# A change to a kernel

A Trainium2 kernel in raw Bass. Each change is traced through the code before it is run; then its result is given, and at the end why.

## The inputs

From the reference program:

~~~python
D_MODEL = 1024
BATCH = 1
SEQ = 256
DEPTH = 1
CHUNK = 64
D_SSM = D_MODEL // 2
SSM_GROUP = 16
N_GROUPS = D_SSM // SSM_GROUP
STATE = 64
N_HEADS = 8
HEAD_DIM = 64
D_ATTN = N_HEADS * HEAD_DIM
D_IN = D_SSM + 3 * D_ATTN
D_FF = 4 * D_MODEL
Q_BLOCK = 128
EPS = 1e-6
DT_MIN = 1e-3
DT_MAX = 1e-1
DEPTH_2 = 2
MLA_HEADS = 8
MLA_NOPE = 64
MLA_ROPE = 32
MLA_V = 64
MLA_Q_RANK = 256
MLA_KV_RANK = 128
NSA_HEADS = 8
NSA_KV_HEADS = 2
NSA_HPG = NSA_HEADS // NSA_KV_HEADS
NSA_HD = 64
NSA_ROT = NSA_HD // 4
L_CMP = 32
S_CMP = 16
CMP_HIDDEN = 128
L_SLC = 64
N_SEL = 16
WINDOW = 512
ROPE_THETA = 500000.0
D_FF_2 = 2816
ALPHA = (2 * DEPTH_2) ** 0.25
BETA = (8 * DEPTH_2) ** -0.25
LN_EPS = 1e-5
RMS_EPS = 1e-6
NEG = -1e30
BIG = 1e30
SPLITS = (MLA_Q_RANK, MLA_KV_RANK, MLA_ROPE, NSA_HEADS * NSA_HD, 6 * NSA_KV_HEADS * NSA_HD, 3 * NSA_HEADS, D_MODEL, D_MODEL)
D_IN_2 = sum(SPLITS)
_drawn_inputs = setup_inputs
def setup_inputs(seed=0):
    out = dict(first_inputs(seed))
    for name, value in second_inputs(seed + 1).items():
        if name != "x":
            out[name + "_2"] = value
    return out
def setup_inputs(seed=0):
    import zlib
    import numpy as np
    out = dict(_drawn_inputs(seed))
    spreads = {}
    factors = {'norm_mix': 5.144,
     'A_re': 64.0,
     'A_im': 3.159,
     'log_dt': 3.368,
     'B_re': 4.492,
     'B_im': 4.495,
     'C_re': 4.512,
     'C_im': 4.514,
     'b_glu': 8.0,
     'b_gate': 8.0,
     'norm_mlp': 3.25,
     'norm_final': 2.691,
     'q_norm_g_2': 8.0,
     'kv_norm_g_2': 8.0,
     'cmp_pe_k_2': 8.0,
     'cmp_k_w1_2': 3.432,
     'cmp_k_b1_2': 37.444,
     'cmp_k_w2_2': 3.366,
     'cmp_pe_v_2': 6.732,
     'cmp_v_b1_2': 8.0}
    for name, (base, spread) in spreads.items():
        noise = np.random.default_rng([zlib.crc32(name.encode()), seed]).standard_normal(out[name].shape)
        drawn = base * np.exp(spread * noise) if base else spread * noise
        out[name] = __import__('jax').numpy.asarray(drawn.astype(out[name].dtype))
    for name, factor in factors.items():
        out[name] = (out[name] * factor).astype(out[name].dtype)
    return out
~~~

## The kernel

This version passes the check below. Parts that the changes do not touch are left out, as marked.

~~~python
from contextlib import ExitStack
import numpy as np
import concourse.bass as bass
from concourse import mybir
F32 = mybir.dt.float32
F32R = mybir.dt.float32r
BF16 = mybir.dt.bfloat16
ALU = mybir.AluOpType
ACT = mybir.ActivationFunctionType
AX = mybir.AxisListType
P = 128
T = 256
# ... lines 13 to 63 left out
SLABS1 = FF1 // (2 * P)
# ... lines 65 to 87 left out
def plan():
    slabs, used, last = [], [0, 0, 0], [1, 2]
    def oldest():
        return 3 - sum(last)
    def add(what, part, slot=None):
        if slot is None:
            slot = oldest()
        slabs.append((what, part, slot, used[slot]))
# ... lines 96 to 99 left out
    def mark(name):
        where[name] = len(slabs)
# ... lines 102 to 120 left out
    for i in range(1, SLABS1):
        add("ff1", i, s)
        add("ff2", i - 1, d)
    add("ff2", SLABS1 - 1)
# ... lines 125 to 160 left out
    return slabs, where
def hybrid_ssm_attention_kernel(nc, a, out):
    slabs, where = plan()
    for n, (_, _, slot, _u) in enumerate(slabs):
        assert n == 0 or slabs[n - 1][2] != slot
# ... lines 166 to 168 left out
    for what, part, slot, _u in slabs:
        total[slot] += num_loads(what, part)
        loads_so_far.append(total[slot])
    with ExitStack() as ctx:
# ... lines 173 to 176 left out
        banks = ctx.enter_context(nc.psum_tensor("bank", [P, 8, 512], F32))
        bank = [banks[:, i, :] for i in range(8)]
# ... lines 179 to 208 left out
        earlier = sb("earlier", [P, P], BF16)
# ... lines 210 to 257 left out
        up_half_out, up_sum = sem("up_half_out"), sem("up_sum")
# ... lines 259 to 264 left out
        def chain(eng, count, s, ins):
            count[0] += 1
            ins.then_inc(s, 1)
            eng.wait_ge(s, count[0])
# ... lines 269 to 334 left out
        def sp_slab(sp, n, part=None, more=0):
            what, p0, slot, u = slabs[n]
            part = p0 if part is None else part
            if not (isinstance(more, int) and u + more == 0):
                sp.wait_ge(split[slot], more + u)
            for dst, src in slab_loads(what, part, slot):
                sp.dma_start(dst, src).then_inc(raw_full[slot], 16)
        def slab_pieces(buf, n, halves):
            what, part, slot, _u = slabs[n]
# ... lines 344 to 349 left out
        def act_round(act, n, more=0):
            what, part, slot, u = slabs[n]
            act.wait_ge(raw_full[slot], more * 16 + 16 * loads_so_far[n])
            if not (isinstance(more, int) and u + more == 0):
                act.wait_ge(used[slot], more + u)
# ... lines 355 to 357 left out
        def dve_split(dve, n, more=0):
            what, part, slot, u = slabs[n]
            dve.wait_ge(rounded[slot], more + u + 1)
# ... lines 361 to 363 left out
        def act_round_half(act, n, j):
            _w, _p, slot, u = slabs[n]
# ... lines 366 to 372 left out
        def dve_split_quarter(dve, n, j):
            _w, _p, slot, u = slabs[n]
# ... lines 375 to 381 left out
        def pe_slab(pe, n, more=0):
            slot, u = slabs[n][2:]
            pe.wait_ge(split[slot], more + u + 1)
# ... lines 385 to 404 left out
            for tt in range(NTT):
                pe.wait_ge(seeded, 2 * (j - 1) + tt + 1)
                for half in range(2):
                    mm = rows_part(pe, slot, b0, xh, xl, k0, tt, half)
            mm.then_inc(used[slot], 1)
        def rows_two(pe, b0, j, wait_a, wait_b):
            slot_a, *a = wait_a()
            for half in range(2):
                rows_part(pe, slot_a, b0, *a, 0, half)
            slot_b, *b = wait_b()
            for half in range(2):
                rows_part(pe, slot_b, b0, *b, 0, half).then_inc(tok_half, 1)
            for half in range(2):
                mm = rows_part(pe, slot_a, b0, *a, 1, half)
            mm.then_inc(used[slot_a], 1)
            rows_part(pe, slot_b, b0, *b, 1, 0).then_inc(tok_half, 1)
            if j < J_LAST:
                turn_half(pe, j, 0)
            rows_part(pe, slot_b, b0, *b, 1, 1).then_inc(used[slot_b], 1)
        def ffn_pe(pe, n0, iters, has_up, ih0, j):
            per = 3 if has_up else 2
            def up_half(n, more, b, by_tile=False):
                slot = pe_slab(pe, n, more)
                def upper(f, k):
                    return pe.matmul(two(bank[b + f]), slab_view(wh, slot, KD, WCOLS)[:, k, f * P:(f + 1) * P],
                                     u_parts[:, k, :, :], start=k == 0, stop=False, skip_group_check=True)
                def lower(f, k):
                    return pe.matmul(bank[b + f][:, 0:T], slab_view(wl, slot, KD, WCOLS)[:, k, f * P:(f + 1) * P], uh[:, k, :],
                                     start=False, stop=k == KD - 1, skip_group_check=True)
                for f in range(2):
                    for k in range(KD):
                        upper(f, k)
                    for k in range(KD):
                        mm = lower(f, k)
                    if by_tile and f == 0:
                        mm.then_inc(tile_done, 1)
                mm.then_inc(used[slot], 1)
            def first_gate(n, b):
                slot = pe_slab(pe, n)
                w, v = slab_view(wh, slot, KD, WCOLS), slab_view(wl, slot, KD, WCOLS)
                for tt in range(NTT):
                    c = slice(tt * P, (tt + 1) * P)
                    if tt == 1:
                        turn_half(pe, j - 1, 1)
                    for k in range(KD):
                        if k % 4 == 0:
                            pe.wait_ge(norm_out, parts_count(j - 1, tt, k // 4))
                        for f in range(2):
                            pe.matmul(two(bank[b + f])[:, :, c], w[:, k, f * P:(f + 1) * P], u_parts[:, k, :, c],
                                      start=tt + k == 0, stop=False, skip_group_check=True)
                            mm = pe.matmul(bank[b + f][:, c], v[:, k, f * P:(f + 1) * P], uh[:, k, c], start=False,
                                           stop=k == KD - 1, skip_group_check=True)
                mm.then_inc(used[slot], 1)
            def gate(n, more=0, i=None, b=4):
                if i is not None:
                    pe.wait_ge(gate_sum, i + ih0)
                up_half(n, more, b)
            def down(n, i, more=0):
                slot = pe_slab(pe, n, more)
                pe.wait_ge(hid_ready, i + ih0 + 1)
                rows_pe(pe, slot, 0, hh, hl, 0, j)
            def last_hidden(n, i, xh, xl):
                slot = pe_slab(pe, n)
                pe.wait_ge(hid_ready, i + ih0 + 1)
                return slot, xh, xl, 0
            if not has_up:
                pe.wait_ge(res_copy_act, 2)
            first_gate(n0, 4)
            if has_up:
                up_half(n0 + 1, 0, 6)
            n1 = n0 + (2 if has_up else 1)
            if not has_up:
                pe.wait_ge(res_copy_act, 4)
                gate(n1, b=6)
                down(n1 + 1, 0)
            with pe.Fori(1 if has_up else 2, iters - 1, 1) as i:
                gate(n1, i - 1, i)
                down(n1 + 1, i - 1, i - 1)
                if has_up:
                    up_half(n1 + 2, i - 1, 6)
# ... lines 485 to 490 stand in the diff
        def ffn_split(eng, do, n0, iters, has_up, epilogue, opening, then=None):
# ... lines 492 to 499 stand in the diff
            def turn(i, more, at):
                step(at, "gate", i, more)
                step(at + 1, "down", i - 1, more)
                if has_up:
                    step(at + 2, "up", i, more)
            opening()
            with eng.Fori(2, iters - 2, 1) as i:
                turn(i, i - 1, n1)
            turn(iters - 2, 0, n1 + per * (iters - 3))
            last = n1 + per * (iters - 2)
            do(eng, last + 2)
            epilogue("gate", last, iters - 1, 0)
            if last + 3 < len(slabs):
                do(eng, last + 3)
            if then is not None:
                then("gate", iters - 1)
            if has_up:
                epilogue("up", last + 1, iters - 1, 0)
                if last + 4 < len(slabs):
                    do(eng, last + 4)
            epilogue("down", last + per - 1, iters - 2, 0)
            epilogue("down", last + per, iters - 1, 0)
        def gated_net(j):
            return 2 * ((j - 3) // 3) + (j - 3) % 3 // 2
        gate_z, up_z = gates[:, 0:2, :], gates[:, 2:4, :]
        def halves(b):
            return [banks[:, b:b + 2, h * T:(h + 1) * T] for h in range(2)]
        def seed(act, j, b0, scale, tt):
            if b0 == 4:
                act.wait_ge(bank_zero, (j - 1) // 3 + 1)
            else:
                act.wait_ge(norm_out, parts_count(j - 1, 1, 1))
            if j == 2:
                act.wait_ge(res_copy_act, 4)
            for half in range(2):
                ins = act.activation(two(bank[b0 + 2 * tt + half]), feats(res_tok[:, tt, :], half), ACT.Copy, scale=scale)
            ins.then_inc(seeded, 1)
        def ffn_act_engine(act, n0, iters, has_up, ih0, j, scale):
            def epilogue(what, n, i, more):
                if what == "down":
                    return
                slot, u = slabs[n][2:]
                if what == "up" and isinstance(i, int) and i == iters - 1:
                    act.wait_ge(tile_done, gated_net(j) + 1)
                    act.copy(up_z[:, 0, :], bank[6][:, T:2 * T]).then_inc(tile_half, 1)
                    act.wait_ge(used[slot], more + u + 1)
                    act.copy(up_z[:, 1, :], bank[7][:, T:2 * T]).then_inc(up_half_out, 1)
                    return
                act.wait_ge(used[slot], more + u + 1)
                if what == "up":
                    act.copy(up_z, halves(6)[1]).then_inc(up_half_out, 1)
                    return
                if not (isinstance(i, int) and i == 0):
                    act.wait_ge(hid_ready, i + ih0)
                b = 6 if isinstance(i, int) and i == 1 and not has_up else 4
                act.copy(gate_z, halves(b)[1]).then_inc(gate_half, 1)
            def silu(what, i):
                if what == "gate" and has_up:
                    act.wait_ge(gate_sum, i + ih0 + 1)
                    act.activation(act_out[:, :, :], gate_z, ACT.Silu).then_inc(ffn_act, 1)
            def opening_gated():
                act_round(act, n0 + 3)
                epilogue("gate", n0, 0, 0)
                act_round(act, n0 + 2)
                silu("gate", 0)
                epilogue("up", n0 + 1, 0, 0)
                seed(act, j, 0, scale, 0)
                act_round(act, n0 + 4)
                epilogue("gate", n0 + 2, 1, 0)
                seed(act, j, 0, scale, 1)
                silu("gate", 1)
                act_round(act, n0 + 5)
                epilogue("up", n0 + 4, 1, 0)
                act_round(act, n0 + 6)
            def opening_plain():
                act_round(act, n0 + 2)
                epilogue("gate", n0, 0, 0)
                for tt in range(NTT):
                    seed(act, j, 0, scale, tt)
                epilogue("gate", n0 + 1, 1, 0)
                act_round(act, n0 + 3)
                act_round(act, n0 + 4)
            ffn_split(act, act_round, n0, iters, has_up, epilogue, opening_gated if has_up else opening_plain, then=silu)
        def ffn_dve_engine(dve, n0, iters, has_up, ih0, j):
            def epilogue(what, n, i, more):
                if what == "gate":
                    dve.wait_ge(gate_half, i + ih0 + 1)
                    b = 6 if isinstance(i, int) and i == 1 and not has_up else 4
                    dve.tensor_tensor(gate_z, gate_z, halves(b)[0], ALU.add).then_inc(gate_sum, 1)
                    if has_up or not (isinstance(i, int) and i in (0, iters - 1)):
                        return
                if has_up and what == "down":
                    return
                if not has_up and what == "down":
                    i = i + 1
                    if isinstance(i, int) and i >= iters - 1:
                        return
                if has_up and isinstance(i, int) and i == iters - 1:
                    link = lambda ins: chain(dve, dve_n, dve_chain, ins)
                    dve.wait_ge(ffn_act, i + (ih0 - SLABS1 + 1))
# ... lines 600 to 604 left out
                    dve.wait_ge(up_half_out, i + (ih0 - SLABS1 + 1))
                    dve.tensor_tensor(up_z[:, 1, :], up_z[:, 1, :], bank[7][:, 0:T], ALU.add).then_inc(up_sum, 1)
                    dve.wait_ge(up_sum, i + (ih0 - SLABS1 + 1))
                    dve.tensor_tensor(hid[:, 1, :], act_out[:, 1, :], up_z[:, 1, :], ALU.mult).then_inc(hid_step, 1)
                    dve.wait_ge(hid_step, 2 * i + (2 * ih0 + 1))
                    dve.tensor_copy(bh[:, 1, :], hid[:, 1, :]).then_inc(hid_step, 1)
                    dve.wait_ge(hid_step, 2 * i + (2 * ih0 + 2))
                    dve.tensor_tensor(bl[:, 1, :], hid[:, 1, :], bh[:, 1, :].bitcast(F32), ALU.subtract).then_inc(hid_ready, 1)
                    return
                if has_up:
                    dve.wait_ge(up_half_out, i + (ih0 - SLABS1 + 1))
                    dve.tensor_tensor(up_z, up_z, halves(6)[0], ALU.add).then_inc(up_sum, 1)
                    dve.wait_ge(up_sum, i + (ih0 - SLABS1 + 1))
                    dve.wait_ge(ffn_act, i + (ih0 - SLABS1 + 1))
                    dve.tensor_tensor(hid[:, :, :], act_out[:, :, :], up_z, ALU.mult).then_inc(hid_step, 1)
                else:
                    if what == "down":
                        slot, u = slabs[n][2:]
                        dve.wait_ge(used[slot], more + u + 1)
                    dve.wait_ge(gate_sum, i + ih0 + 1)
                    dve.scalar_tensor_tensor(out=hid[:, :, :], in0=gate_z, scalar=0.0, in1=gate_z,
                                             op0=ALU.max, op1=ALU.mult).then_inc(hid_step, 1)
                dve.wait_ge(hid_step, 2 * i + (2 * ih0 + 1))
                last = isinstance(i, int) and i == iters - 1
                xh, xl = (bh[:, 0:2, :], bl[:, 0:2, :]) if last else (hh[:, :, :], hl[:, :, :])
                dve.tensor_copy(xh, hid[:, :, :]).then_inc(hid_step, 1)
                dve.wait_ge(hid_step, 2 * i + (2 * ih0 + 2))
# ... lines 632 to 649 left out
            ffn_split(dve, dve_split, n0, iters, has_up, epilogue, opening_gated if has_up else opening_plain)
# ... lines 651 to 668 left out
        LAST_SLAB = [None, where["out1"] + 3, where["ffn1"] + 2 * SLABS1 - 1]
# ... lines 670 to 848 left out
        def used_by(n):
            return slabs[n][2], slabs[n][3] + 1
        def wait_used(eng, n):
            slot, c = used_by(n)
            eng.wait_ge(used[slot], c)
# ... lines 854 to 881 left out
        def lin_quarter(pe, n, b, j):
            slot = slabs[n][2]
# ... lines 884 to 891 left out
        def lin_tokens(pe, n, b, c0, width, c, kt=KD, at=0, xa=uh, xb=ul):
            slot = slabs[n][2]
# ... lines 894 to 921 left out
        def b1_sp(sp):
# ... lines 923 to 943 left out
            with sp.Fori(1, SLABS1, 1) as i:
# ... lines 945 to 948 left out
            sp_slab(sp, n0 + 2 * SLABS1 - 1)
# ... lines 950 to 987 left out
        def start_vectors(eng, names):
            for name in names:
# ... lines 990 to 995 left out
                eng.dma_start(rows_in[r0:r0 + src.shape[0], 0:P], src).then_inc(vec_in, 16)
# ... lines 997 to 1245 left out
        def pe_slab1(pe, g, half=None):
            n, b = N_IN1 + g, 4 + g % 2
            slot = slabs[n][2]
# ... lines 1249 to 1265 left out
        def b1_pe(pe):
# ... lines 1267 to 1364 left out
            ffn_pe(pe, N_FFN1, SLABS1, False, 0, 2)
# ... lines 1366 to 1426 left out
        def b1_act(act):
# ... lines 1428 to 1546 left out
            ffn_act_engine(act, N_FFN1, SLABS1, False, 0, 2, 0.5)
            big_act(act, 2, N_FFN1 + 2 * SLABS1 + 1, 1)
        def b1_dve(dve):
# ... lines 1550 to 1634 left out
            ffn_dve_engine(dve, N_FFN1, SLABS1, False, 0, 2)
            big_dve(dve, 2, True, N_FFN1 + 2 * SLABS1 + 1)
# ... lines 1637 to 1767 left out
        def b2_pe(pe, l):
            nj = BIG[("fa", l)]
            ffn_pe(pe, where[("fa", l)], SLABS2, True, SLABS1 + 2 * l * SLABS2, nj)
            n0 = where[("in2", l)]
            first_tokens(pe, n0, 5, nj)
            for i in range(6):
# ... lines 1774 to 1781 left out
                slot = slabs[n][2]
# ... lines 1783 to 1917 left out
            ffn_pe(pe, where[("fb", l)], SLABS2, True, SLABS1 + (2 * l + 1) * SLABS2, nj + 2)
# ... lines 1919 to 1950 left out
        def b2_act(act, l):
            link = lambda ins: chain(act, act_n, act_chain, ins)
            nj = BIG[("fa", l)]
            ffn_act_engine(act, where[("fa", l)], SLABS2, True, SLABS1 + 2 * l * SLABS2, nj, 2 * ALPHA)
# ... lines 1955 to 2042 left out
            ffn_act_engine(act, where[("fb", l)], SLABS2, True, SLABS1 + (2 * l + 1) * SLABS2, nj + 2, 2 * ALPHA)
# ... lines 2044 to 2081 left out
        def b2_dve(dve, l):
# ... lines 2083 to 2085 left out
            ffn_dve_engine(dve, where[("fa", l)], SLABS2, True, SLABS1 + 2 * l * SLABS2, nj)
# ... lines 2087 to 2184 left out
            ffn_dve_engine(dve, where[("fb", l)], SLABS2, True, SLABS1 + (2 * l + 1) * SLABS2, nj + 2)
# ... lines 2186 to 2259 left out
~~~

## The check

Each version is built for the chip and then run in the instruction-level simulator with its race detector on. The run must end, and the outputs must be finite and agree with the reference within bounds. A version can fail by a data race, a semaphore race, a deadlock, NaN or inf, wrong values, a read of memory that it has not written, or a refusal by the build. The simulator fills memory that was never written with NaN and refuses most reads of bytes that still belong to an earlier tile. The race detector takes semaphore waits and drains, with what follows from them, as order. Queue order serves between TensorE's matmuls and transposes, except in the row-tile case below; on another engine it does not order a compute instruction's write after an earlier compute instruction's read, whatever the distance. It also counts as data races, when nothing orders them, two engines on one PSUM bank and 32-partition quadrant, reads included; two matmuls from different row tiles of one tiling mode into one bank and quadrant; and two Pool instructions in which different Q7 cores both read or both write the same 16 partitions, the cores being counted from each operand's start partition. A wait on an engine's compute instruction covers its earlier compute instructions. Most reads of SBUF or PSUM bytes last written under another tensor's name are refused, padding included.

## Change 1, to the kernel above

~~~diff
--- before.py
+++ after.py
@@ -485,6 +485,7 @@
             n1 += per * (iters - 2)
             gate(n1, 0, iters - 1)
             if has_up:
+                pe.wait_ge(up_sum, iters - 1 + (ih0 - SLABS1))
                 up_half(n1 + 1, 0, 6, by_tile=True)
             rows_two(pe, 0, j, lambda: last_hidden(n1 + per - 1, iters - 2, hh, hl),
                      lambda: last_hidden(n1 + per, iters - 1, bh, bl))
@@ -492,8 +493,10 @@
             per = 3 if has_up else 2
             n1 = n0 + per - 1
             def step(n, what, i, more=0):
+                if has_up:
+                    do(eng, n + 2, more)
                 epilogue(what, n, i, more)
-                if n + 2 < len(slabs):
+                if not has_up:
                     do(eng, n + 2, more)
                 if then is not None:
                     then(what, i)
~~~

### Trace

1. The hunks. (a) `ffn_pe` gains `pe.wait_ge(up_sum, iters - 1 + (ih0 - SLABS1))` before the tail `up_half` into banks 6 and 7; gated networks only. (b) `step` in `ffn_split`: gated networks run `do(eng, n + 2, more)` before `epilogue`; it touches `raw_full`, `used`, `rounded`, `split`. (c) The plain call keeps its place, and the guard `n + 2 < len(slabs)` goes.

2. The guard. `step` is called only from `turn`. The largest gated step is `at + 2` of `turn(iters - 2, ...)`; with `last = at + 3`, its `n + 2` is `last + 1`. That slab is used by `epilogue("up", last + 1, ...)`, so it exists. Plain: `at + 1 + 2 = last + 1` exists too. No index escapes.

3. Slab sequence. Gated trip i has gate `at`, down(i-1) `at+1`, up `at+2`; the loop adds only `more` to each slot count, so each slot is used once a trip. In a loop trip slab n+2 follows n-1 in its slot. The opening ends at `n0 + 6`; trip 2 begins at `n0 + 5` with `do(n0 + 7)`. The order of rounds and splits is unchanged.

4. Does ACT now wait on something its own epilogue must release? Gate step i: the round of `at+2` waits `used` of up i-1, which PE runs before gate i. Down step: the round of `at+3` waits gate i, which needs `gate_sum` of gate i-1, an earlier epilogue. Up step of a loop trip: the round of `at+4` waits down i-1, which needs `hid_ready` i-1, produced by the DVE up epilogue of the previous turn. For i=2 that epilogue is in the left-out DVE opening, which this diff does not alter. None depends on the delayed epilogue. SP refills wait on an earlier `split`, so the raw loads can arrive.

5. Which orders did the old late split supply? The split of `at+2` comes before gate epilogue i now, yet after up epilogue i-1. Banks 6 and 7 in a middle trip: PE `down` waits `hid_ready, i + ih0 + 1` for i-1, before `up_half` i. That count comes after both bank reads of up i-1, so the loop stays ordered without the split.

6. Tail: PE runs `gate(n1, 0, iters - 1)` and then up iters-1, with no down between. Formerly split `last + 1` came after up epilogue iters-2; now it comes before. Could PE overwrite banks 6 and 7 during those reads? The new wait decides it. DVE itself waits `i + (ih0 - SLABS1 + 1)` after its bank add; at i=iters-2 that is `iters - 1 + (ih0 - SLABS1)`, exactly the new number. DVE first waited `up_half_out`, so the ACT bank copy is covered as well. For l=0 "fa" the base is 0; for "fb" it is SLABS2, matching one increment a trip. The last trip prints one `up_sum` increment; lines 600 to 604 are left out, but the self-wait in that block needs the same total.

7. Can the new wait hang? DVE reaches the add after splitting `last + 1`; ACT rounds that after up iters-2. ACT up epilogue iters-2 needs `used` of up iters-2, already queued on PE before the final gate. That gate needs split `last`, made in the down step, and `gate_sum` of iters-2. Everything lies ahead of PE's new wait, so it is met.

8. Banks 4 and 5: each gate after the first waits `gate_sum` explicitly, and DVE adds after `gate_half`, so both readers are done. The moved split carried nothing there.

9. SBUF. `hh`, `hl` of trip i are written after `up_half_out` i, from ACT after `used` of up i, which follows down i-1 on PE; the Trainium skill states that matmuls complete in program order. `gate_z` and `up_z`: ACT waits `hid_ready` of i-1 in its gate epilogue before copying. `act_out`: silu comes after that same wait. `hid` on DVE is rewritten after `ffn_act` i, which implies `hid_ready` i-1, so the write after read has a semaphore.

10. Weight buffers: rounding slab n+2 still waits PE's `used` of the slab before it in its slot, and DVE waits `rounded`. PE had waited the old `split`, so DVE's earlier reads of that slot are covered. The bodies at 355 to 363 are left out; their waits and arguments are unchanged.

11. Weighing: all semaphores touched keep their single incrementing engine and their counts. The riskiest access is the tail up matmul into banks 6 and 7 against the trip iters-2 reads, and the added `up_sum` wait closes it exactly. A pass is the forecast.

Verdict before the run: it passes the check (chance of passing: 91 in 100).

### Result

The version passed the check. It also gave the right result on a Trainium2 chip.

## Why change 1 passed

A near version failed with a data race:

~~~text
PsumBankConflict: PSUM bank conflict (core 0): PE WRITE(bank) and the earlier Activation READ(bank) both use PSUM bank 6, partitions 0-31, and nothing orders them: the earlier instruction is Activation instruction #309 and engine PE is only synchronized with Activation instructions through #308.
Prior Instruction I-1142 : ACT TensorCopy wait:S[used0]>=34 out=[dt.float32@gates_set+512:[[4096, 128], [1, 512]]] in=[dt.float32@bank_set+3328:[[4096, 128], [512, 2], [1, 256]]]  update:S[up_half_out]++1
[cut]
~~~

From that version to this one:

~~~diff
--- before.py
+++ after.py
@@ -486,4 +486,5 @@
             gate(n1, 0, iters - 1)
             if has_up:
+                pe.wait_ge(up_sum, iters - 1 + (ih0 - SLABS1))
                 up_half(n1 + 1, 0, 6, by_tile=True)
             rows_two(pe, 0, j, lambda: last_hidden(n1 + per - 1, iters - 2, hh, hl),
~~~

The weak place is the gated tail. A middle trip runs `down` between two uses of banks 6 and 7, and its `hid_ready` wait follows both reads. The tail `up_half` has no `down` after the final gate.

Before the change, the wait in `pe_slab` on `split` gave the order, since ACT and DVE finished the up epilogue of trip iters - 2 before rounding and splitting `last + 1`. With `do` ahead of `epilogue`, that split no longer proves the reads are over.

The near version differs only by lacking `pe.wait_ge(up_sum, iters - 1 + (ih0 - SLABS1))`. Its message names a PE write against an ACT read of bank 6. The read's output is `gates_set+512`, its input spans two banks of 256 columns and it updates `up_half_out`, which matches `act.copy(up_z, halves(6)[1])`. The trip is likely iters - 2. PE was ordered through Activation #308; the read is #309.

The added count is the value `up_sum` reaches after DVE's add of trip iters - 2. That add reads the lower halves and first waits for `up_half_out`, so one wait covers both readers. The deciding rule, from the stated check, is that two engines on one PSUM bank and quadrant need an order, reads included; the PSUM page of the Trainium skill says the same of the chip.

The trace in hindsight. The forecast was right. Step 6 decided it: it asked whether the tail could overwrite banks 6 and 7, and matched the new wait to DVE's own count for i = iters - 2. Step 5 correctly separated the middle trips, which `hid_ready` protects. The pass settles the deadlock doubt of step 7. Step 3 rested on the left-out slot plan for the gated networks, step 4 on the left-out DVE opening and step 10 on the left-out bodies of the round and split; step 6 took the single `up_sum` increment of the last trip across left-out lines.

To carry over. When a slab's round and split move ahead of the epilogue that reads PSUM, check each matmul whose only order against those reads was the slab's `split` wait, especially in a tail that lacks the loop's intervening step. The replacement, one wait or several, must cover the last reader's read and the other engine's read too.
